# A change to a kernel

A Trainium2 kernel in raw Bass. Each change is traced through the code before it is run; then its result is given, and at the end why.

## The inputs

From the reference program:

~~~python
D_MODEL = 1024
BATCH = 1
SEQ = 128
DEPTH = 1
DEC_BATCH = 1
DEC_SEQ = 1024
PAST_LEN = 128
GRID_W = 64
FOURIER_GROUPS = 4
FOURIER_WIDTH = D_MODEL // 4
FOURIER_GROUP_DIM = FOURIER_WIDTH // FOURIER_GROUPS
POOL_WINDOWS = (2, 4, 8, 16)
POOL_WIDTH = D_MODEL // 4
POOL_GROUP_DIM = POOL_WIDTH // len(POOL_WINDOWS)
MLSTM_HEADS = 4
MLSTM_WIDTH = D_MODEL // 2
MLSTM_HEAD_DIM = MLSTM_WIDTH // MLSTM_HEADS
MLSTM_CHUNK = 64
N_DIR = 2
N_BRANCH = 3
N_GATE_COLS = N_DIR * 2 * MLSTM_HEADS
D_FF = -(-8 * D_MODEL // (3 * 256)) * 256
IN_WIDTHS = (FOURIER_WIDTH, POOL_WIDTH, MLSTM_WIDTH, MLSTM_WIDTH, MLSTM_WIDTH, MLSTM_WIDTH, N_GATE_COLS, N_BRANCH * D_MODEL)
IN_SPLITS = tuple(sum(IN_WIDTHS[:i + 1]) for i in range(len(IN_WIDTHS) - 1))
D_IN = sum(IN_WIDTHS)
RMS_EPS = 1e-6
POS_BASE = 10000.0
kernel_name = 'hybrid_fourier_pool_mlstm_flow_step'
_drawn_inputs = setup_inputs
def setup_inputs(seed: int = 0) -> dict:
    key = jax.random.key(seed)
    ks = jax.random.split(key, 20)
    H, DH = MLSTM_HEADS, MLSTM_HEAD_DIM
    nrm = jax.random.normal
    gate_base = jnp.stack([jnp.zeros((H,), jnp.float32), jnp.linspace(3.0, 6.0, H, dtype=jnp.float32)])
    return {
        'x_prompt': nrm(ks[0], (BATCH, SEQ, D_MODEL), jnp.float32),
        'x_sample': nrm(ks[1], (DEC_BATCH, DEC_SEQ, D_MODEL), jnp.float32),
        'state_C': 0.3 * nrm(ks[2], (DEC_BATCH, DEPTH, N_DIR, H, DH, DH), jnp.float32),
        'state_n': 0.3 * nrm(ks[3], (DEC_BATCH, DEPTH, N_DIR, H, DH), jnp.float32),
        'state_m': nrm(ks[4], (DEC_BATCH, DEPTH, N_DIR, H), jnp.float32),
        'c': nrm(ks[5], (DEC_BATCH, D_MODEL), jnp.float32),
        'c_ctx': nrm(ks[6], (D_MODEL,), jnp.float32),
        'w_ada': 0.5 * D_MODEL ** -0.5 * nrm(ks[7], (DEPTH, D_MODEL, 6 * D_MODEL), jnp.float32),
        'b_ada': 0.02 * nrm(ks[8], (DEPTH, 6 * D_MODEL), jnp.float32),
        'norm_g': 1.0 + 0.05 * nrm(ks[9], (DEPTH, 4, D_MODEL), jnp.float32),
        'w_in': D_MODEL ** -0.5 * nrm(ks[10], (DEPTH, D_MODEL, D_IN), jnp.float32),
        'b_gate': gate_base[None, None] + 0.1 * nrm(ks[11], (DEPTH, N_DIR, 2, H), jnp.float32),
        'w_proj_f': FOURIER_WIDTH ** -0.5 * nrm(ks[12], (DEPTH, FOURIER_WIDTH, D_MODEL), jnp.float32),
        'w_pool': POOL_GROUP_DIM ** -0.5 * nrm(ks[13], (DEPTH, len(POOL_WINDOWS), POOL_GROUP_DIM, POOL_GROUP_DIM), jnp.float32),
        'pool_scale': 1.0 + 0.1 * nrm(ks[14], (DEPTH, POOL_WIDTH), jnp.float32),
        'w_proj_p': POOL_WIDTH ** -0.5 * nrm(ks[15], (DEPTH, POOL_WIDTH, D_MODEL), jnp.float32),
        'w_proj_m': MLSTM_WIDTH ** -0.5 * nrm(ks[16], (DEPTH, MLSTM_WIDTH, D_MODEL), jnp.float32),
        'w_out': D_MODEL ** -0.5 * nrm(ks[17], (DEPTH, D_MODEL, D_MODEL), jnp.float32),
        'w_ffn_in': D_MODEL ** -0.5 * nrm(ks[18], (DEPTH, D_MODEL, 2 * D_FF), jnp.float32),
        'w_ffn_out': D_FF ** -0.5 * nrm(ks[19], (DEPTH, D_FF, D_MODEL), jnp.float32),
    }
def setup_inputs(seed=0):
    import zlib
    import numpy as np
    out = dict(_drawn_inputs(seed))
    spreads = {}
    factors = {'pool_scale': 4.319, 'state_C': 2.851, 'state_m': 2.821}
    for name, (base, spread) in spreads.items():
        noise = np.random.default_rng([zlib.crc32(name.encode()), seed]).standard_normal(out[name].shape)
        drawn = base * np.exp(spread * noise) if base else spread * noise
        out[name] = __import__('jax').numpy.asarray(drawn.astype(out[name].dtype))
    for name, factor in factors.items():
        out[name] = (out[name] * factor).astype(out[name].dtype)
    return out
~~~

## The kernel

This version passes the check below. Parts that the changes do not touch are left out, as marked.

~~~python
from contextlib import ExitStack
import concourse.bass as bass
import numpy as np
from concourse import mybir
F32 = mybir.dt.float32
F32R = mybir.dt.float32r
ACT = mybir.ActivationFunctionType
ALU = mybir.AluOpType
AX = mybir.AxisListType
P = 128
D = 1024
KT = D // P
LAT, CTX = 1024, 128
T = LAT + CTX
NT = T // P
GW = 384
NG = T // GW
GRID_W = 64
FW = 256
GD = 64
MW = 512
H, DH = 4, 128
NGC = 16
DFF = 2816
FT = DFF // P
WINDOWS = (2, 4, 8, 16)
EPS = 1e-6
RAW, SPL = 4, 4
NEG = -1e30
NJ = NT * H
C1 = DH + 1
# ... lines 32 to 40 left out
AHEAD = 3
ZA_UNITS = 4
ZI_G = Z1_UNITS
# ... lines 44 to 46 left out
U_ZB = U_F + F_UNITS
U_E = U_ZB + Z2_UNITS - ZA_UNITS
ZI_T = ZI_G + 1
ZI_P = ZI_T + ZA_UNITS
ZI_M = ZI_P + 4
ZI_C = ZI_M + 2 * (LAT // P)
ZI_H = ZI_C + 2
Z_COUNT = Z1_UNITS + 1 + Z2_UNITS
assert ZI_H + 2 == Z_COUNT
# ... lines 56 to 68 stand in the diff
CB = {}
# ... lines 70 to 72 left out
    CB[_name] = slice(_at, _at + _w)
    _at += _w
CB_W, CB_EARLY = _at, CB["sum2"].stop
# ... lines 76 to 123 left out
def build(nc, x_prompt, x_sample, state_C, state_n, state_m, vectors, w_ada, w_stream, b_gate, w_pool,
          k_base, k_cst, k_dft, y_prompt, y_sample, new_C, new_n, new_m):
    z_dram = nc.dram_tensor("z_scratch", (Z1_UNITS + Z2_UNITS, P, T), F32).ap()
    mix_dram = nc.dram_tensor("mix_scratch", (KT, P, T), F32).ap()
    kv_dram = nc.dram_tensor("kv_scratch", (NT, P, 2 * MW), F32).ap()
    x_dram = nc.dram_tensor("x_scratch", (KT, P, T), F32).ap()
    g_dram = nc.dram_tensor("g_scratch", (2 * NT, H * P), F32).ap()
    h_dram = nc.dram_tensor("h_scratch", (2 * NT, P, MW), F32).ap()
    with ExitStack() as top:
        def sb(stack, name, shape, dt=F32):
            return stack.enter_context(nc.sbuf_tensor(name, shape, dt))
        def sem(name):
            return top.enter_context(nc.semaphore(name))
        bank = [top.enter_context(nc.psum_tensor(f"bank{i}", [P, 512], F32)) for i in range(8)]
# ... lines 138 to 141 left out
        ident, ones = base[:, 0:P], base[:, P:2 * P]
# ... lines 143 to 148 left out
        eps = sb(top, "eps", [P, 1])
# ... lines 150 to 157 stand in the diff
        gz = sb(s1, "gz", [P, T])
        z_st = sb(s1, "z_st", [P, 2, T])
# ... lines 160 to 162 left out
        h_hi = sb(s1, "h_hi", [P, KT, T], F32R)
# ... lines 164 to 166 left out
        h_lo = sb(s1, "h_lo", [P, KT, T], F32R)
        s2 = ExitStack()
# ... lines 169 to 174 left out
        s2 = ExitStack()
# ... lines 176 to 188 left out
        s2 = ExitStack()
        st_lat = sb(s2, "st_lat", [P, 2, H, C1])
        st_ctx = sb(s2, "st_ctx", [P, 2, H, C1])
# ... lines 192 to 199 left out
        lf, absf, lse, cum, al, mtok, mprev, mnew, gneg, em, sdec, wst, carry, blast, mlast = (
            gate(n) for n in ("lf", "absf", "lse", "cum", "al", "mtok", "mprev", "mnew", "gneg", "em", "sdec",
                              "wst", "carry", "blast", "mlast"))
# ... lines 203 to 206 left out
        s2p = ExitStack()
        m_st = sb(s2p, "m_st", [P, 2, GW])
# ... lines 209 to 214 stand in the diff
        v_sb = sb(s2m, "v_sb", [P, 2, H, C1])
# ... lines 216 to 251 stand in the diff
        s_whi, s_wlo, s_unit = sem("w_hi_ready"), sem("w_lo_ready"), sem("unit_multiplied")
        s_base, s_early = sem("base_landed"), sem("early_constants_landed")
        s_arow, s_aturn, s_cz = sem("ada_row_ready"), sem("ada_turned"), sem("c_zeroed")
        s_const, s_rows, s_vec, s_vecc, s_cpad = (sem(n) for n in ("const_landed", "rows_landed", "vec_transposed",
# ... lines 256 to 267 left out
        s_zmm, s_zev = sem("z_multiplied"), sem("z_evacuated")
        s_zst = [sem(f"z_stored{i}") for i in range(2)]
        s_zt = [sem(f"zt_landed{i}") for i in range(3)]
        s_spill, s_back = sem("x_spilled"), sem("x_back")
# ... lines 272 to 284 left out
        s_qk, s_int, s_iev, s_t, s_e, s_p, s_wv, s_intra, s_kvm, s_num, s_den, s_hd, s_cup = (
            sem(n) for n in ("scores_ready", "inter_ready", "inter_evacuated", "logw_ready", "expw_ready",
                             "probs_ready", "wv_ready", "intra_ready", "kv_ready", "num_ready", "den_chain",
# ... lines 288 to 297 stand in the diff
        s_mg = [sem(f"merge_landed{i}") for i in range(MG)]
        s_sg = sem("merge_sigmoid_ready")
        s_ym, s_ya, s_yh, s_yl = (sem(n) for n in ("branches_gated", "y_summed", "y_high", "y_low"))
        s_e2e = sem("out_evacuated")
        s_sa, s_ff, s_fh, s_fl = (sem(n) for n in ("silu_a_ready", "f_ready", "f_high", "f_low"))
        s_foe = sem("ffn_out_evacuated")
# ... lines 304 to 310 stand in the diff
                 ("FI", (0, 6, 11)), ("FO", 0),
                 ("FI", (1, 0, 2)), ("ST", "o0"), ("FI", (1, 2, 4)), ("OT", 0), ("FI", (1, 4, 6)), ("ST", "x2"),
# ... lines 313 to 318 stand in the diff
                ("FO", 0): (("HN", "x1"), ("SQ", "o0")), ("FI", (1, 2, 4)): (("X", "o0"),),
                ("FI", (1, 4, 6)): (("SQ", "x2"),), ("FO", 1): (("HN", "x2"), ("SQ", "o1")),
# ... lines 321 to 391 left out
        def mm3(pe, out, a_hi, a_lo, b_hi, b_lo, start, stop):
            pe.matmul(out, a_hi, b_hi, start=start, stop=False)
            pe.matmul(out, a_hi, b_lo, start=False, stop=False)
            return pe.matmul(out, a_lo, b_hi, start=False, stop=stop)
# ... lines 396 to 399 left out
        def ktile(k):
            return slice(k * P, (k + 1) * P)
# ... lines 402 to 409 left out
        def chunk(i, d):
# ... lines 411 to 416 stand in the diff
            return a[:, d, c] if isinstance(c, int) else a[:, d, bass.ds(c, 1), :].rearrange("p a h -> p (a h)")
        def z_number(zi, shift):
# ... lines 419 to 423 left out
        def _(sp):
# ... lines 425 to 441 left out
            for n in range(ADA_FIRST):
# ... lines 443 to 449 stand in the diff
                    sp.wait_ge(s_unit, i * 12 + (n0 - RAW + 1))
                    load(n0 % RAW, w_stream[bass.ds(i * RAW + u, 1)])
                    if first and u == 0:
                        sp.wait_ge(s_unit, n0 + 1 - RAW + 1)
# ... lines 454 to 485 left out
        def _(pe):
# ... lines 487 to 548 left out
            def z_part(zi, zi0, shift, b, first=False):
                if b == 0:
                    if shift is None:
# ... lines 552 to 566 stand in the diff
                for b in range(NG):
                    z_part(zi, zi0, None, b, first)
# ... lines 569 to 582 left out
                        ada_turn(ADA_UNITS // ADA_G - 1, 1)
# ... lines 584 to 590 stand in the diff
# ... lines 591 to 723 left out
            def ml_state(i, d):
# ... lines 725 to 729 left out
                m.then_inc(s_kvm, 1)
            def ml_step(i, d, st, first, zi, zi0):
                z_part(zi, zi0, SHIFT_B, 0)
                ml_scores(i, d, st, first)
                z_part(zi, zi0, SHIFT_B, 1)
# ... lines 735 to 766 stand in the diff
                pooling_and_gates()
                mlstm()
# ... lines 769 to 776 stand in the diff
                    if not (first and c0 < 2):
                        pe.wait_ge(s_ym, c * 3 + (3 * KT * g - 3))
                    for b, ks in enumerate(((0, 1), (2, 3), (4, 5, 6, 7))):
                        for k in ks:
# ... lines 781 to 792 stand in the diff
                return sum(s == "ST" for s, _ in ORDER[:at])
            def e2(which):
# ... lines 795 to 819 left out
                def turn(i, first):
                    for u in range(4):
                        unit_ready(i * 4 + (n0 + u))
                        if not (first and g == 0):
                            if u % 2 == 0:
                                pe.wait_ge(s_sa, i * 2 + (FT * g + u // 2 - 1))
                            else:
                                pe.wait_ge(s_ff, i * 2 + (FT * g + u // 2 - 1))
                        for k in range(KT):
                            if first and u == 0:
                                pe.wait_ge(s_nl, KT * number["HN", f"x{g}"] + k + 1)
                            wh, wl = W((n0 + u) % SPL, k)
                            m = mm3(pe, bank[u][:, 0:GW], wh, wl, h2_hi[:, k, :], h2_lo[:, k, :], k == 0,
                                    k == KT - 1)
                        m.then_inc(s_unit, 1)
# ... lines 835 to 897 left out
        def _(act):
# ... lines 899 to 940 left out
            def hn_piece(which, j):
# ... lines 942 to 954 left out
                for a, b, col in halves(g):
                    act.activation(t[:, a:b], t[:, a:b], ACT.Identity, bias=shift[:, j, col:col + 1],
                                   scale=scale[:, j, col:col + 1]).then_inc(s_nf, 1)
                act.wait_ge(s_nf, nf)
                act.copy(h2_hi[:, j], t).then_inc(s_nh, 1)
# ... lines 960 to 966 stand in the diff
                else:
# ... lines 968 to 975 stand in the diff
            def z_unit(zi, zi0, shift, scale=1.0):
                split(z_number(zi, shift) + AHEAD, z_number(zi0, shift) + AHEAD)
                for b in range(NG):
                    z_evac(zi, zi0, shift, b, scale)
            def project():
# ... lines 981 to 986 left out
                for b in range(NG):
                    if b == NG - 1:
# ... lines 989 to 995 stand in the diff
                    act.wait_ge(s_aturn, blk - 1)
                act.copy(ada_row[:, blk % 2], bank[5 + blk % 2][:, :]).then_inc(s_arow, 1)
            def t_tile(c):
                act.wait_ge(s_tmm, 4 * c + 1)
                act.copy(ab_hi[:, c], bank[4][:, :]).then_inc(s_tact, 1)
# ... lines 1001 to 1009 left out
            def pool_b(g):
                for j in range(2):
# ... lines 1012 to 1015 left out
                    act.activation(m_st[:, x % 2, 0:GW], bank[6 + j][:, 0:GW], ACT.Copy,
                                   scale=vec[:, V_PSC + j:V_PSC + j + 1]).then_inc(s_mev, 1)
            def mixers():
                for part in range(NG * ZA_UNITS):
# ... lines 1020 to 1026 stand in the diff
                    split(U_F + i + AHEAD, U_F + i + AHEAD)
                act.wait_ge(s_kvst, 16 * NT)
                for j in range(2):
                    act.wait_ge(s_fmm, 2 * j + 1)
                    act.copy(f_st[:, j, 0:LAT // 2], bank[j][:, :]).then_inc(s_fev, 1)
# ... lines 1032 to 1038 left out
                for what in GATE_PHASE:
# ... lines 1040 to 1049 left out
                    elif what == "G1":
                        act.wait_ge(s_gd, GD_ABS)
                        act.activation(lse[:].rearrange(flat), absf[:].rearrange(flat), ACT.Exp, scale=-1.0).then_inc(s_ga, 1)
                        act.wait_ge(s_ga, 1)
                        act.activation(lse[:].rearrange(flat), lse[:].rearrange(flat), ACT.Ln, bias=1.0).then_inc(s_ga, 1)
                    elif what == "G7":
                        act.wait_ge(s_gd, GD_LOGS)
# ... lines 1057 to 1069 stand in the diff
                    zi = ZI_H + part // NG
# ... lines 1071 to 1090 stand in the diff
                split(zi + (SHIFT_B + AHEAD), zi0 + SHIFT_B + AHEAD)
# ... lines 1092 to 1094 left out
                act.copy(sdec_now[:, d], grow(sdec, d, c)).then_inc(s_sn, 1)
# ... lines 1096 to 1105 left out
                z_evac(zi, zi0, SHIFT_B, 2)
            def mx_piece(g, k):
# ... lines 1108 to 1120 stand in the diff
                        if kind in act_pieces:
# ... lines 1122 to 1124 left out
            def mg_load(g, c):
# ... lines 1126 to 1128 left out
                act.dma_start(mg[:, c % MG], merge[c, :, :, g * GW:(g + 1) * GW]).then_inc(s_mg[c % MG], 16)
            def e1(which):
                g, c_from, c_to = which
# ... lines 1132 to 1142 stand in the diff
                for c in range(c_from, c_to):
                    n = U_E + g * E_UNITS + c
                    split(n + AHEAD, n + AHEAD)
                    act.wait_ge(s_mg[c % MG], 16 * (mg_uses(g, c) + 1))
# ... lines 1147 to 1154 stand in the diff
                        pieces(("E1", which), c - c_from, c_to - c_from)
# ... lines 1156 to 1158 left out
            def yhigh(g, c):
                act.wait_ge(s_ya, 2 * (KT * g + c + 1))
                act.copy(yy_hi[:, c], ya[:, c % 2]).then_inc(s_yh, 1)
            def e2(which):
                g, c_from, c_to = which
                if g and c_from == 0:
                    wait_x(act, f"y{g - 1}")
# ... lines 1166 to 1171 stand in the diff
            def fi(which):
                g, t_from, t_to = which
                n0 = U_FF + g * FF_UNITS
                if g and t_from == 0:
                    act.wait_ge(s_unit, f_unit(g, 0))
# ... lines 1177 to 1179 left out
                def turn(i, first):
                    for u in range(4):
                        split(i * 4 + (n0 + u + AHEAD), n0 + u + AHEAD)
                        if u % 2 == 0:
                            continue
                        if ("FI", which) in WITH:
                            pieces(("FI", which), 2 * (i - t_from) + u // 2, 2 * (t_to - t_from))
                        p = u // 2
                        act.wait_ge(s_unit, i * 4 + (n0 + 2 * p + 1))
                        if not (first and g == 0):
                            act.wait_ge(s_ff, i * 2 + (FT * g + p - 1))
                        act.activation(sa[:, p], bank[2 * p][:, 0:GW], ACT.Silu).then_inc(s_sa, 1)
                        if not (first and p == 0):
                            high(i * 2 + (p - 1), (p - 1) % 2)
# ... lines 1194 to 1209 left out
                def turn(i):
                    for c in range(4):
                        for part in range(3):
                            u = 3 * c + part
                            if n0 + 12 * i + u + AHEAD < U_END:
                                split(i * 12 + (n0 + u + AHEAD), n0 + u + AHEAD)
                        act.wait_ge(s_unit, n0 + 12 * i + 3 * (c + 1))
                        act.copy(y2[:, i * 4 + c], bank[4 + c % 2][:, 0:GW]).then_inc(s_foe, 1)
                        pieces(("FO", g), i * 4 + c, KT)
                turn(0)
                turn(1)
            def ot(g):
                for x in range(6):
                    xx = 6 * g + x
                    act.wait_ge(s_ot, xx + 1)
                    if xx >= 2:
# ... lines 1226 to 1232 stand in the diff
                elif stage == "MIX":
# ... lines 1234 to 1238 left out
        def _(dve):
# ... lines 1240 to 1457 left out
            def ml_step(i, d, st, first, n, n0):
# ... lines 1459 to 1494 left out
                dve.tensor_tensor(num[:, d, :, 0:DH], num[:, d, :, 0:DH], last(den[:, d], DH),
                                  ALU.mult).then_inc(s_hd, 1)
                dve.wait_ge(s_kvm, x + 1)
                for h in range(H):
                    m = dve.scalar_tensor_tensor(st[:, d, h], st[:, d, h], gcol(carry, d, c, h),
# ... lines 1500 to 1544 stand in the diff
                        dve_pieces[kind](w, j)
# ... lines 1546 to 1550 left out
            def e1(which):
                g, c_from, c_to = which
                for c in range(c_from, c_to):
                    n = U_E + g * E_UNITS + c
                    split(n + AHEAD, n + AHEAD)
                    dve.wait_ge(s_unit, n + 1)
# ... lines 1557 to 1559 left out
                        dve.wait_ge(s_yl, x - 1)
# ... lines 1561 to 1567 stand in the diff
                    if c < KT - 1:
# ... lines 1569 to 1587 left out
                def turn(i, first):
                    for u in range(4):
                        split(i * 4 + (n0 + u + AHEAD), n0 + u + AHEAD)
                        if u % 2 == 0:
                            continue
                        if ("FI", which) in WITH:
                            pieces(("FI", which), 2 * (i - t_from) + u // 2, 2 * (t_to - t_from))
                        p = u // 2
                        dve.wait_ge(s_unit, i * 4 + (n0 + 2 * p + 2))
                        dve.wait_ge(s_sa, i * 2 + (FT * g + p + 1))
                        if not (first and g == 0):
                            dve.wait_ge(s_fl, i * 2 + (FT * g + p - 1))
                        dve.tensor_tensor(ff[:, p], sa[:, p], bank[2 * p + 1][:, 0:GW], ALU.mult).then_inc(s_ff, 1)
                        if not (first and p == 0):
                            low(i * 2 + (p - 1), (p - 1) % 2)
# ... lines 1603 to 1631 left out
            def start():
# ... lines 1633 to 1648 left out
                for g in range(NG):
                    r = slice(g * GW, (g + 1) * GW)
                    for k in range(KT + 2):
                        if k < KT and k % 2 == 0:
                            h_full(dve, g, k, s_hf)
                        if k >= 2:
# ... lines 1655 to 1661 stand in the diff
# ... lines 1662 to 1667 left out
        def _(pool):
# ... lines 1669 to 1730 left out
            def ml_load(i, d, first):
                c = chunk(i, d)
                if not first:
                    pool.wait_ge(s_kvm, i * 2 + d - 1)
                t = bass.ds(c * P, P)
                pool.dma_start(q_sb[:, d], z_dram[4:8, :, t].rearrange("a p t -> p a t")).then_inc(s_ld[d], 16)
                pool.dma_start(k_sb[:, d], z_dram[8:12, :, t].rearrange("a p t -> p a t")).then_inc(s_ld[d], 16)
                kv = one(kv_dram[bass.ds(c, 1)])
                pool.dma_start(kt_sb[:, d], kv[:, 0:MW]).then_inc(s_ld[d], 16)
                pool.dma_start(v_sb[:, d, :, 0:DH], kv[:, MW:2 * MW].rearrange("p (h e) -> p h e", h=H)).then_inc(s_ld[d], 16)
                if not first:
                    ml_load_g(i, d)
            def ml_store(i, d):
                pool.wait_ge(s_hd, i * 2 + d + 1)
                pool.dma_start(one(h_dram[bass.ds(chunk(i, d) + NT * d, 1)]).rearrange("p (h e) -> p h e", h=H),
                               num[:, d, :, 0:DH]).then_inc(s_hst[d], 16)
# ... lines 1747 to 1749 left out
            pool.dma_start(g_dram.rearrange("a (h t) -> (a h) t", h=H), g_rows[:, :]).then_inc(s_gst, 16)
# ... lines 1751 to 1800 stand in the diff
# ... lines 1801 to 1853 left out
    base, cst, dft = shape_constants()
# ... lines 1855 to 1869 left out
~~~

## The check

Each version is built for the chip and then run in the instruction-level simulator with its race detector on. The run must end, and the outputs must be finite and agree with the reference within bounds. A version can fail by a data race, a semaphore race, a deadlock, NaN or inf, wrong values, a read of memory that it has not written, or a refusal by the build. The simulator fills memory that was never written with NaN and refuses most reads of bytes that still belong to an earlier tile. The race detector takes semaphore waits and drains, with what follows from them, as order. Queue order serves between TensorE's matmuls and transposes, except in the row-tile case below; on another engine it does not order a compute instruction's write after an earlier compute instruction's read, whatever the distance. It also counts as data races, when nothing orders them, two engines on one PSUM bank and 32-partition quadrant, reads included; two matmuls from different row tiles of one tiling mode into one bank and quadrant; and two Pool instructions in which different Q7 cores both read or both write the same 16 partitions, the cores being counted from each operand's start partition. A wait on an engine's compute instruction covers its earlier compute instructions. Most reads of SBUF or PSUM bytes last written under another tensor's name are refused, padding included.

## Change 1, to the kernel above

~~~diff
--- before.py
+++ after.py
@@ -56,13 +56,15 @@
 SHIFT_A, SHIFT_B = ADA_UNITS, ADA_UNITS + F_UNITS
 assert Z1_UNITS * 2 == ADA_UNITS - ADA_FIRST
 TURNED = {0: 0, 1: 1, 3: 2, 4: 3, 6: 4, 7: 5, 9: 6, 10: 7, 11: 8}
-HM_TILES = ((), (0, 1), (2, 3), (4, 5), (6, 7), (8,))
+HM_TILES = (3, 4, 2, 5, 1, 6, 0, 7, 8)
+HM_FIRST = 5
+HM_AFTER = (7, 8)
 GATE_PHASE = ("Pa0", "z", "Pb0", "Pa1", "z", "Pb1", "Pa2", "z", "Pb2", "z", "G1", "z", "G2", "z", "G3", "z", "G4",
               "z", "G5", "z", "G6", "z", "z", "z", "G7")
 E_UNITS = 2 * KT
 U_FF = U_E + NG * E_UNITS
 FO_K = (8, 7, 7)
-MG, MX = 3, 3
+MG, MX = 3, 2
 FF_UNITS = 2 * FT + len(FO_K) * KT
 U_END = U_FF + NG * FF_UNITS
 V_C, V_CTX, V_BADA, V_NORM, V_PSC, V_ROWS = 0, 8, 16, 64, 96, 98
@@ -150,8 +152,14 @@
         acc = sb(top, "acc", [P, GW])
         rstd = sb(top, "rstd", [P, GW])
         s1 = ExitStack()
-        cst = sb(s1, "cst", [P, CB_W])
-        K = {n: cst[:, s] for n, s in CB.items()}
+        cst = sb(s1, "cst", [P, CB["pool"].start])
+        s1h = ExitStack()
+        hf_sb = sb(s1h, "hf_sb", [P, 2, 2, MW])
+        s1h.close()
+        cst_p = sb(s1, "cst_p", [P, CB_W - CB["pool"].start])
+        K = {n: cst[:, s] for n, s in CB.items() if n not in ("pool", "cb")}
+        for n in ("pool", "cb"):
+            K[n] = cst_p[:, CB[n].start - CB["pool"].start:CB[n].stop - CB["pool"].start]
         s1r = ExitStack()
         rstd1 = sb(s1r, "rstd1", [P, T])
         s1r.close()
@@ -209,6 +217,7 @@
         pT = sb(s2p, "pT", [P, 2, GW])
         s2p.close()
         s2m = ExitStack()
+        num = sb(s2m, "num", [P, 2, H, C1])
         q_sb = sb(s2m, "q_sb", [P, 2, H, P])
         k_sb = sb(s2m, "k_sb", [P, 2, H, P])
         kt_sb = sb(s2m, "kt_sb", [P, 2, MW])
@@ -216,36 +225,36 @@
         g_sb = sb(s2m, "g_sb", [P, 2, H, P])
         ew = sb(s2m, "ew", [P, 2, H, P])
         wv = sb(s2m, "wv", [P, 2, H, C1])
-        num = sb(s2m, "num", [P, 2, H, C1])
+        sb(s2m, "o_pad", [P, 944])
+        o_sb = sb(s2m, "o_sb", [P, 2, H, P])
         s2m.close()
-        hf_sb = sb(s2, "hf_sb", [P, 3, 2, MW])
-        o_sb = sb(s2, "o_sb", [P, 3, H, P])
-        hs = sb(s2, "hs", [P, 3, MW])
-        ho = sb(s2, "ho", [P, 3, H, P])
         s2.close()
         s1.close()
         s3 = ExitStack()
-        xT2 = sb(s3, "xT2", [P, KT, T])
         y2 = sb(s3, "y2", [P, KT, GW])
         h2_hi = sb(s3, "h2_hi", [P, KT, GW], F32R)
         h2_lo = sb(s3, "h2_lo", [P, KT, GW], F32R)
         tmp3 = sb(s3, "tmp3", [P, 4, GW])
         s3a = ExitStack()
-        mx_hi = sb(s3a, "mx_hi", [P, KT, GW], F32R)
-        mx_lo = sb(s3a, "mx_lo", [P, KT, GW], F32R)
         mg = sb(s3a, "mg", [P, MG, 3, GW])
         ya = sb(s3a, "ya", [P, 2, GW])
         yb = sb(s3a, "yb", [P, 2, GW])
         yy_hi = sb(s3a, "yy_hi", [P, KT, GW], F32R)
         yy_lo = sb(s3a, "yy_lo", [P, KT, GW], F32R)
-        acc_x = sb(s3a, "acc_x", [P, GW])
-        rstd_x = sb(s3a, "rstd_x", [P, GW])
-        mx_in = sb(s3a, "mx_in", [P, MX, GW])
         s3a.close()
-        o_st = sb(s3, "o_st", [P, 2, 512])
+        f_hi = sb(s3, "f_hi", [P, FT, GW], F32R)
         sa = sb(s3, "sa", [P, 2, GW])
         ff = sb(s3, "ff", [P, 2, GW])
-        f_hi = sb(s3, "f_hi", [P, FT, GW], F32R)
+        o_st = sb(s3, "o_st", [P, 2, 512])
+        sb(s3, "f_pad", [P, 128])
+        xT2 = sb(s3, "xT2", [P, KT, T])
+        s3c = ExitStack()
+        mx_hi = sb(s3c, "mx_hi", [P, KT, GW], F32R)
+        mx_lo = sb(s3c, "mx_lo", [P, KT, GW], F32R)
+        mx_in = sb(s3c, "mx_in", [P, MX, GW])
+        acc_x = sb(s3c, "acc_x", [P, GW])
+        rstd_x = sb(s3c, "rstd_x", [P, GW])
+        s3c.close()
         f_lo = sb(s3, "f_lo", [P, FT, GW], F32R)
         s3.close()
         s_raw = [sem(f"raw_landed{i}") for i in range(RAW)]
@@ -288,10 +297,10 @@
                              "h_ready", "state_updated"))
         s_sn = sem("decays_ready")
         s_hst = [sem(f"h_stored{i}") for i in range(2)]
-        s_hl = [sem(f"h_landed{i}") for i in range(3)]
-        s_ol = [sem(f"o_landed{i}") for i in range(3)]
-        s_hs, s_ht, s_ho, s_so = sem("h_summed"), sem("h_transposed"), sem("h_gated"), sem("o_sigmoid_ready")
-        s_host = [sem(f"hm_stored{i}") for i in range(3)]
+        s_hl = [sem(f"h_landed{i}") for i in range(2)]
+        s_ol = [sem(f"o_landed{i}") for i in range(2)]
+        s_hs, s_ht, s_ho = sem("h_summed"), sem("h_transposed"), sem("h_gated")
+        s_host = [sem(f"hm_stored{i}") for i in range(2)]
         s_new = sem("new_state_stored")
         s_mx = [sem(f"mx_landed{i}") for i in range(MX)]
         s_mxh, s_mxl = sem("mx_high"), sem("mx_low")
@@ -304,7 +313,7 @@
         s_ot, s_oe = sem("out_transposed"), sem("out_staged")
         s_ost = [sem(f"out_stored{i}") for i in range(2)]
         ORDER = [("START", None), ("MIX", None),
-                 ("MX", 0), ("E1", (0, 0, 8)), ("E2", (0, 0, 8)), ("E1", (1, 0, 1)), ("ST", "y0"), ("E1", (1, 1, 8)),
+                 ("E1", (0, 0, 8)), ("E2", (0, 0, 8)), ("E1", (1, 0, 1)), ("ST", "y0"), ("E1", (1, 1, 8)),
                  ("E2", (1, 0, 4)), ("E2", (1, 4, 8)), ("E1", (2, 0, 2)), ("ST", "x0"), ("ST", "y1"),
                  ("E1", (2, 2, 8)), ("E2", (2, 0, 8)),
                  ("FI", (0, 0, 2)), ("ST", "y2"), ("FI", (0, 2, 4)), ("FI", (0, 4, 6)), ("ST", "x1"),
@@ -313,6 +322,7 @@
                  ("FI", (1, 6, 11)), ("FO", 1),
                  ("FI", (2, 0, 2)), ("ST", "o1"), ("FI", (2, 2, 4)), ("OT", 1), ("FI", (2, 4, 11)), ("FO", 2),
                  ("ST", "o2"), ("X", "o2"), ("OT", 2)]
+        MX_PARTS = ((), (0, 1), (2, 3), (4, 5), (6,), (7,))
         WITH = {("E2", (0, 0, 8)): (("MX", 1), ("SQ", "y0")), ("E1", (1, 1, 8)): (("X", "y0"),),
                 ("E2", (1, 0, 4)): (("MX", 2), ("SQ", "x0")), ("E2", (1, 4, 8)): (("SQ", "y1"),),
                 ("E1", (2, 2, 8)): (("X", "y1"),), ("E2", (2, 0, 8)): (("HN", "x0"), ("SQ", "y2")), ("FI", (0, 2, 4)): (("X", "y2"),), ("FI", (0, 4, 6)): (("SQ", "x1"),),
@@ -411,6 +421,12 @@
             if isinstance(i, int) and i == NT - 1:
                 return i
             return i if d == 0 else i * -1 + (NT - 2)
+        def hm_turned(x):
+            n = x - (2 * HM_FIRST + 1)
+            return n if n >= 0 else None
+        def hm_summed(x):
+            n = x - 2 * HM_FIRST
+            return n if n >= 0 else None
         def gcol(a, d, c, h):
             return a[:, d, :, h][:, c:c + 1] if isinstance(c, int) else a[:, d, :, h][:, bass.ds(c, 1)]
         def grow(a, d, c):
@@ -443,7 +459,8 @@
                 if n >= RAW:
                     sp.wait_ge(s_unit, n - RAW + 1)
                 load(n % RAW, w_ada[n:n + 1])
-            sp.dma_start(cst[:, CB_EARLY:], k_cst[:, CB_EARLY:]).then_inc(s_const, 16)
+            sp.dma_start(cst[:, CB_EARLY:], k_cst[:, CB_EARLY:CB["pool"].start]).then_inc(s_const, 16)
+            sp.dma_start(cst_p[:], k_cst[:, CB["pool"].start:]).then_inc(s_const, 16)
             def z1_turn(i, first):
                 for u in range(RAW):
                     n0 = ADA_FIRST + 3 * u
@@ -552,15 +569,14 @@
                         pe.wait_ge(s_wlo, zi + 1)
                     else:
                         unit_ready(z_number(zi, shift))
-                j = 3 * zi0 + b
-                if not (first and j < 4):
-                    pe.wait_ge(s_zev, zi * 3 + b - 3)
+                if not (first and zi0 == 0):
+                    pe.wait_ge(s_zev, zi * 3 + b - 2)
                 for k in range(KT):
                     if first and zi0 == 0:
                         pe.wait_ge(s_hlo, KT * b + k + 1)
                     wh, wl = W(z_number(zi0, shift) % SPL, k)
                     r = slice(b * GW, (b + 1) * GW)
-                    m = mm3(pe, bank[j % 4][:, 0:GW], wh, wl, h_hi[:, k, r], h_lo[:, k, r], k == 0, k == KT - 1)
+                    m = mm3(pe, bank[b][:, 0:GW], wh, wl, h_hi[:, k, r], h_lo[:, k, r], k == 0, k == KT - 1)
                 m.then_inc(s_unit if b == NG - 1 else s_zmm, 1)
             def z_unit(zi, zi0, first, i):
                 blk = ADA_FIRST // ADA_G + zi0 // 2
@@ -584,7 +600,7 @@
             def t_tile(c):
                 pe.wait_ge(s_zt[0], 16 * (c + 1))
                 if c == 0:
-                    pe.wait_ge(s_const, 16)
+                    pe.wait_ge(s_const, 32)
                     pe.wait_ge(s_mod, 2)
                 if c:
                     pe.wait_ge(s_tact, 2 * c)
@@ -735,32 +751,29 @@
                 ml_values(i, d)
                 z_part(zi, zi0, SHIFT_B, 2)
                 ml_state(i, d)
+                n = hm_turned(2 * i + d)
+                if n is not None:
+                    h_turn(n)
+            def h_turn(n):
+                pe.wait_ge(s_hs, n + 1)
+                if n:
+                    pe.wait_ge(s_ho, n)
+                for h in range(H):
+                    m = pe.transpose(bank[3][:, ktile(h)], hf_sb[:, n % 2, 0, ktile(h)], ident)
+                m.then_inc(s_ht, 1)
             def mlstm():
-                def turn(t, first):
-                    for s in range(2):
-                        for d in range(2):
-                            ml_step(t * 2 + s, d, st_lat, first and s == 0, t * 4 + (ZI_M + 2 * s + d),
-                                    ZI_M + 2 * s + d)
                 pe.wait_ge(s_st0, 64)
                 pe.wait_ge(s_set, 3)
-                turn(0, True)
-                with pe.Fori(1, (NT - 1) // 2) as t:
-                    turn(t, False)
+                for i in range(NT - 1):
+                    for d in range(2):
+                        ml_step(i, d, st_lat, i == 0, ZI_M + 2 * i + d, ZI_M + 2 * i + d)
                 for d in range(2):
                     ml_step(NT - 1, d, st_ctx, False, ZI_C + d, ZI_C + d)
             def hm():
                 for part in range(2 * NG):
                     z_part(ZI_H + part // NG, ZI_H + part // NG, SHIFT_B, part % NG)
-                    if part == 0:
-                        pe.wait_ge(s_num, 2 * NT)
-                        pe.wait_ge(s_cup, 2 * NT)
-                    for c in HM_TILES[part]:
-                        pe.wait_ge(s_hs, c + 1)
-                        if c >= 3:
-                            pe.wait_ge(s_ho, c - 2)
-                        for h in range(H):
-                            m = pe.transpose(bank[5 + c % 3][:, ktile(h)], hs[:, c % 3, ktile(h)], ident)
-                        m.then_inc(s_ht, 1)
+                    if part < len(HM_AFTER):
+                        h_turn(HM_AFTER[part])
             def mixers():
                 token_major()
                 fourier()
@@ -769,8 +782,6 @@
                 hm()
             def e1(which):
                 g, c_from, c_to = which
-                if g == 0:
-                    pe.wait_ge(s_zev, 3 * Z_COUNT)
                 def one(c, c0, first):
                     n = c + (U_E + g * E_UNITS)
                     unit_ready(n)
@@ -781,12 +792,15 @@
                             if c == 0:
                                 pe.wait_ge(s_mxl, KT * g + k + 1)
                             wh, wl = W((U_E + c0) % SPL, k)
-                            m = mm3(pe, bank[3 * (c0 % 2) + b][:, 0:GW], wh, wl, mx_hi[:, k, :], mx_lo[:, k, :],
+                            m = mm3(pe, bank[3 - 3 * (c0 % 2) + b][:, 0:GW], wh, wl, mx_hi[:, k, :], mx_lo[:, k, :],
                                     k == ks[0], k == ks[-1])
                     m.then_inc(s_unit, 1)
                 for c in range(c_from, c_to):
+                    if g == 0 and c == 0:
+                        pe.wait_ge(s_ho, NT)
+                        pe.wait_ge(s_cup, 2 * NT)
                     if g == 0 and c == 1:
-                        pe.wait_ge(s_ho, NT)
+                        pe.wait_ge(s_zev, 3 * Z_COUNT)
                     one(c, c, g == 0)
             def stats_before(stage, which):
                 at = ORDER.index((stage, which))
@@ -960,7 +974,7 @@
             def hn(which):
                 for j in range(KT):
                     hn_piece(which, j)
-            def z_evac(zi, zi0, shift, b, scale=1.0):
+            def z_evac(zi, zi0, shift, b, scale=1.0, func=ACT.Copy):
                 z, z0 = (zi, zi0) if zi0 < ZI_G else (z_row(zi), z_row(zi0))
                 if b == NG - 1:
                     act.wait_ge(s_unit, z_number(zi, shift) + 1)
@@ -968,8 +982,8 @@
                     act.wait_ge(s_zmm, zi * 2 + (b + 1))
                 if b == 0 and z0 >= 2:
                     act.wait_ge(s_zst[z0 % 2], 16 * (z // 2) if isinstance(z, int) else (z - z0) * 8 + 16 * (z0 // 2))
-                act.activation(z_st[:, z0 % 2, b * GW:(b + 1) * GW], bank[(3 * zi0 + b) % 4][:, 0:GW],
-                               ACT.Copy, scale=scale).then_inc(s_zev, 1)
+                act.activation(z_st[:, z0 % 2, b * GW:(b + 1) * GW], bank[b][:, 0:GW], func,
+                               scale=scale).then_inc(s_zev, 1)
                 if b == NG - 1:
                     act.wait_ge(s_zev, zi * 3 + 3)
                     act.dma_start(z_dram[bass.ds(z, 1)].rearrange("a p n -> (a p) n"), z_st[:, z0 % 2]).then_inc(s_zst[z0 % 2], 16)
@@ -989,7 +1003,7 @@
                         act.wait_ge(s_unit, U_G + 1)
                     else:
                         act.wait_ge(s_zmm, 2 * ZI_G + b + 1)
-                    act.copy(gz[:, b * GW:(b + 1) * GW], bank[(3 * ZI_G + b) % 4][:, 0:GW]).then_inc(s_zev, 1)
+                    act.copy(gz[:, b * GW:(b + 1) * GW], bank[b][:, 0:GW]).then_inc(s_zev, 1)
             def ada_out(blk, n):
                 act.wait_ge(s_unit, n + 1)
                 if blk >= 2:
@@ -1020,7 +1034,7 @@
                     zi = ZI_T + part // NG
                     if part % NG == 0:
                         split(zi + SHIFT_A + AHEAD, zi + SHIFT_A + AHEAD)
-                    z_evac(zi, zi, SHIFT_A, part % NG)
+                    z_evac(zi, zi, SHIFT_A, part % NG, func=ACT.Sigmoid)
                     if part in TURNED:
                         t_tile(TURNED[part])
                 for i in range(F_UNITS):
@@ -1057,13 +1071,9 @@
                         for a in (em, sdec, wst, carry):
                             act.activation(a[:].rearrange(flat), a[:].rearrange(flat), ACT.Exp).then_inc(s_ga, 1)
                         act.wait_ge(s_ga, 6)
-                def turn(t):
-                    for s in range(2):
-                        for d in range(2):
-                            ml_step(t * 2 + s, d, t * 4 + (ZI_M + 2 * s + d), ZI_M + 2 * s + d)
-                turn(0)
-                with act.Fori(1, (NT - 1) // 2) as t:
-                    turn(t)
+                for i in range(NT - 1):
+                    for d in range(2):
+                        ml_step(i, d, ZI_M + 2 * i + d, ZI_M + 2 * i + d)
                 for d in range(2):
                     ml_step(NT - 1, d, ZI_C + d, ZI_C + d)
                 for part in range(2 * NG):
@@ -1071,20 +1081,9 @@
                     if part % NG == 0:
                         split(zi + SHIFT_B + AHEAD, zi + SHIFT_B + AHEAD)
                     z_evac(zi, zi, SHIFT_B, part % NG)
-                    for c in HM_TILES[part]:
-                        act.wait_ge(s_ol[c % 3], 16 * (c // 3 + 1))
-                        act.activation(o_sb[:, c % 3].rearrange("p h t -> p (h t)"),
-                                       o_sb[:, c % 3].rearrange("p h t -> p (h t)"), ACT.Sigmoid).then_inc(s_so, 1)
-                    for c in HM_TILES[part + 1] if part + 1 < len(HM_TILES) else ():
-                        o_load(c)
-            def o_load(c):
-                if c == 0:
-                    act.wait_ge(s_hst[0], 16 * NT)
-                    act.wait_ge(s_hst[1], 16 * NT)
-                if c >= 3:
-                    act.wait_ge(s_ho, c - 2)
-                act.dma_start(o_sb[:, c % 3],
-                              z_dram[16:20, :, c * P:(c + 1) * P].rearrange("a p t -> p a t")).then_inc(s_ol[c % 3], 16)
+                    if part:
+                        for k in MX_PARTS[part]:
+                            mx_piece(0, k)
             def ml_step(i, d, zi, zi0):
                 x = i * 2 + d
                 c = chunk(i, d)
@@ -1108,13 +1107,10 @@
                 x = KT * g + k
                 act.wait_ge(s_mx[x % MX], 16 * (x // MX + 1))
                 if x == 0:
-                    act.wait_ge(s_unit, U_E)
+                    act.wait_ge(s_kvm, 2 * NT)
                 if g and k == 0:
                     act.wait_ge(s_unit, e_unit(g - 1, KT))
                 act.copy(mx_hi[:, k], mx_in[:, x % MX]).then_inc(s_mxh, 1)
-            def mx(g):
-                for k in range(KT):
-                    mx_piece(g, k)
             def pieces(stage, i, n):
                 for kind, w in WITH.get(stage, ()):
                     for j in piece_range(kind, i, n):
@@ -1132,11 +1128,10 @@
                 if g and c_from == 0:
                     act.wait_ge(s_unit, e_unit(g, 0))
                 if g == 0 and c_from == 0:
-                    for u in range(3):
-                        act.wait_ge(s_host[u], 16 * NT // 3)
-                    act.wait_ge(s_new, 80)
                     for u in range(2):
                         act.wait_ge(s_zst[u], 8 * (Z_COUNT - 1))
+                    act.wait_ge(s_host[0], 16 * 5)
+                    act.wait_ge(s_host[1], 16 * 4)
                 if c_from == 0:
                     for c in range(MG):
                         mg_load(g, c)
@@ -1147,8 +1142,6 @@
                     act.activation(mg[:, c % MG], mg[:, c % MG], ACT.Sigmoid).then_inc(s_sg, 1)
                     if 1 <= c <= KT - MG:
                         mg_load(g, c - 1 + MG)
-                    if g == 0:
-                        act.dma_start(xT2[:, c], x_dram[c]).then_inc(s_back, 16)
                     if c:
                         yhigh(g, c - 1)
                     if c < KT - 1:
@@ -1166,6 +1159,10 @@
                 for c in range(c_from, c_to):
                     n = U_E + g * E_UNITS + KT + c
                     split(n + AHEAD, n + AHEAD)
+                    if g == 0:
+                        if c == 0:
+                            act.wait_ge(s_new, 80)
+                        act.dma_start(xT2[:, c], x_dram[c]).then_inc(s_back, 16)
                     act.wait_ge(s_unit, n + 1)
                     act.copy(y2[:, c], bank[6 + c % 2][:, 0:GW]).then_inc(s_e2e, 1)
                     pieces(("E2", which), c - c_from, c_to - c_from)
@@ -1226,7 +1223,7 @@
                         act.wait_ge(s_ost[x % 2], 16 * (xx // 2))
                     act.copy(o_st[:, x % 2], bank[4 + x % 4][:, :]).then_inc(s_oe, 1)
             silu_vectors()
-            stages = {"ST": stat, "HN": hn, "MX": mx, "E1": e1, "E2": e2, "FI": fi, "FO": fo, "OT": ot}
+            stages = {"ST": stat, "HN": hn, "E1": e1, "E2": e2, "FI": fi, "FO": fo, "OT": ot}
             for stage, w in ORDER:
                 if stage == "START":
                     start()
@@ -1500,45 +1497,49 @@
                                                  bank[5 + h // 2][:, C1 * (h % 2):C1 * (h % 2 + 1)], ALU.mult,
                                                  ALU.add)
                 m.then_inc(s_cup, 1)
+                turned, summed = hm_turned(x), hm_summed(x)
+                if turned is not None:
+                    h_gate(turned)
+                if summed is not None:
+                    h_sum(summed)
+            def h_sum(n):
+                out = hf_sb[:, n % 2, 0]
+                if n == NT - 1:
+                    dve.wait_ge(s_ht, n - 1)
+                    dve.wait_ge(s_hd, 2 * NT)
+                    dve.tensor_tensor(out.rearrange("p (h e) -> p h e", h=H), num[:, 0, :, 0:DH], num[:, 1, :, 0:DH],
+                                      ALU.add).then_inc(s_hs, 1)
+                else:
+                    dve.wait_ge(s_hl[n % 2], 16 * (n // 2 + 1))
+                    dve.tensor_tensor(out, out, hf_sb[:, n % 2, 1], ALU.add).then_inc(s_hs, 1)
+            def h_gate(n):
+                dve.wait_ge(s_ht, n + 1)
+                dve.wait_ge(s_ol[n % 2], 16 * (n // 2 + 1))
+                o = o_sb[:, n % 2].rearrange("p h t -> p (h t)")
+                dve.tensor_tensor(o, o, bank[3][:, :], ALU.mult).then_inc(s_ho, 1)
             def mlstm():
-                def turn(t, first):
-                    for s in range(2):
-                        for d in range(2):
-                            n0 = ZI_M + SHIFT_B + AHEAD + 2 * s + d
-                            ml_step(t * 2 + s, d, st_lat, first and s == 0, t * 4 + n0, n0)
                 dve.wait_ge(s_ga, 6)
                 dve.wait_ge(s_st0, 64)
-                turn(0, True)
-                with dve.Fori(1, (NT - 1) // 2) as t:
-                    turn(t, False)
+                for i in range(NT - 1):
+                    for d in range(2):
+                        n = ZI_M + SHIFT_B + AHEAD + 2 * i + d
+                        ml_step(i, d, st_lat, i == 0, n, n)
                 for d in range(2):
                     n = ZI_C + SHIFT_B + AHEAD + d
                     ml_step(NT - 1, d, st_ctx, False, n, n)
+                h_sum(NT - 1)
                 for part in range(2 * NG):
                     if part % NG == 0:
                         n = ZI_H + SHIFT_B + AHEAD + part // NG
                         split(n, n)
-                    tiles = HM_TILES[part]
-                    for c in tiles:
-                        dve.wait_ge(s_hl[c % 3], 16 * (c // 3 + 1))
-                        if c >= 3:
-                            dve.wait_ge(s_ht, c - 2)
-                        dve.tensor_tensor(hs[:, c % 3], hf_sb[:, c % 3, 0], hf_sb[:, c % 3, 1], ALU.add).then_inc(s_hs, 1)
-                    for c in tiles:
-                        dve.wait_ge(s_ht, c + 1)
-                        dve.wait_ge(s_so, c + 1)
-                        if c >= 3:
-                            dve.wait_ge(s_host[c % 3], 16 * (c // 3))
-                        dve.tensor_tensor(ho[:, c % 3].rearrange("p h t -> p (h t)"),
-                                          o_sb[:, c % 3].rearrange("p h t -> p (h t)"), bank[5 + c % 3][:, :],
-                                          ALU.mult).then_inc(s_ho, 1)
+                    if part < len(HM_AFTER):
+                        h_gate(HM_AFTER[part])
+                    for k in MX_PARTS[part]:
+                        mx_piece(0, k)
             def mx_piece(g, k):
                 dve.wait_ge(s_mxh, KT * g + k + 1)
                 dve.tensor_tensor(mx_lo[:, k], mx_in[:, (KT * g + k) % MX], mx_hi[:, k].bitcast(F32),
                                   ALU.subtract).then_inc(s_mxl, 1)
-            def mx(g):
-                for k in range(KT):
-                    mx_piece(g, k)
             def pieces(stage, i, n):
                 for kind, w in WITH.get(stage, ()):
                     for j in piece_range(kind, i, n):
@@ -1561,7 +1562,7 @@
                     for b in range(3):
                         if b and x:
                             dve.wait_ge(s_ya, 2 * (x - 1) + b)
-                        dve.tensor_tensor(yb[:, b - 1] if b else ya[:, c % 2], mg[:, c % MG, b], bank[3 * (c % 2) + b][:, 0:GW],
+                        dve.tensor_tensor(yb[:, b - 1] if b else ya[:, c % 2], mg[:, c % MG, b], bank[3 - 3 * (c % 2) + b][:, 0:GW],
                                           ALU.mult).then_inc(s_ym, 1)
                     if c:
                         ylow(g, c - 1)
@@ -1655,7 +1656,7 @@
                             dve.wait_ge(s_hh, KT * g + k - 1)
                             dve.tensor_tensor(h_lo[:, k - 2, r], xn[:, k - 2, r], h_hi[:, k - 2, r].bitcast(F32),
                                               ALU.subtract).then_inc(s_hlo, 1)
-            stages = {"ST": stat, "HN": hn, "X": xstage, "MX": mx, "E1": e1, "E2": e2, "FI": fi, "FO": fo}
+            stages = {"ST": stat, "HN": hn, "X": xstage, "E1": e1, "E2": e2, "FI": fi, "FO": fo}
             for stage, w in ORDER:
                 if stage == "START":
                     start()
@@ -1751,50 +1752,55 @@
             pool.wait_ge(s_gst, 16)
             for d in range(2):
                 ml_load_g(0, d)
-            with pool.Fori(1, NT - 1) as i:
-                for d in range(2):
-                    ml_store(i - 1, d)
-                    ml_load(i, d, False)
-            for d in range(2):
-                ml_store(NT - 2, d)
-                ml_load(NT - 1, d, False)
-            for d in range(2):
-                ml_store(NT - 1, d)
-                pool.wait_ge(s_cup, 2 * NT - 1 + d)
-                pool.dma_start(new_C[0, 0, d].rearrange("h k v -> k h v"), st_ctx[:, d, :, 0:DH]).then_inc(s_new, 16)
-                pool.dma_start(new_n[0, 0, d].rearrange("h k -> k h"), st_ctx[:, d, :, DH], allow_slow_non_contiguous=True).then_inc(s_new, 16)
-            pool.dma_start(new_m[0], mnew[0:1, :, NT - 1]).then_inc(s_new, 16)
-            pool.wait_ge(s_hst[0], 16 * NT)
-            pool.wait_ge(s_hst[1], 16 * NT)
             both = h_dram.rearrange("(d c) p n -> c p d n", d=2)
-            def hm_load(c):
-                if c >= 3:
-                    pool.wait_ge(s_hs, c - 2)
-                pool.dma_start(hf_sb[:, c % 3], both[c]).then_inc(s_hl[c % 3], 16)
-            def hm_store(c):
-                pool.wait_ge(s_ho, c + 1)
-                pool.dma_start(mix_dram[4:8, :, c * P:(c + 1) * P].rearrange("a p t -> p a t"), ho[:, c % 3]).then_inc(s_host[c % 3], 16)
+            def hm_load(n):
+                c = HM_TILES[n]
+                t = slice(c * P, (c + 1) * P)
+                if c < NT - 1:
+                    if n >= 2:
+                        pool.wait_ge(s_ht, n - 1)
+                    pool.dma_start(hf_sb[:, n % 2], both[c]).then_inc(s_hl[n % 2], 16)
+                if n >= 2:
+                    pool.wait_ge(s_host[n % 2], 16 * (n // 2))
+                pool.dma_start(o_sb[:, n % 2], z_dram[16:20, :, t].rearrange("a p t -> p a t")).then_inc(s_ol[n % 2], 16)
+            def hm_store(n):
+                c = HM_TILES[n]
+                pool.wait_ge(s_ho, n + 1)
+                pool.dma_start(mix_dram[4:8, :, c * P:(c + 1) * P].rearrange("a p t -> p a t"), o_sb[:, n % 2]).then_inc(s_host[n % 2], 16)
             def mx_load(x):
                 g, k = divmod(x, KT)
                 if x >= MX:
                     pool.wait_ge(s_mxl, x - MX + 1)
                 pool.dma_start(mx_in[:, x % MX], mix_dram[k, :, g * GW:(g + 1) * GW]).then_inc(s_mx[x % MX], 16)
-            for c in range(3):
-                hm_load(c)
+            for i in range(1, NT):
+                for d in range(2):
+                    ml_store(i - 1, d)
+                    ml_load(i, d, False)
+                if i >= HM_FIRST:
+                    n = 2 * (i - HM_FIRST)
+                    for d in range(2):
+                        pool.wait_ge(s_hst[d], 16 * i)
+                    for m in range(n, n + 2):
+                        if m >= 2:
+                            hm_store(m - 2)
+                        hm_load(m)
+            hm_store(NT - 3)
+            hm_load(NT - 1)
+            pool.wait_ge(s_kvm, 2 * NT)
             for k in range(MX):
                 mx_load(k)
-            for c in range(NT):
-                hm_store(c)
-                if c + 3 < NT:
-                    hm_load(c + 3)
-            pool.wait_ge(s_new, 80)
-            pool.wait_ge(s_unit, U_E)
-            for u in range(3):
-                pool.wait_ge(s_host[u], 16)
+            hm_store(NT - 2)
+            hm_store(NT - 1)
+            pool.wait_ge(s_host[0], 16 * 4)
             for k in range(MX, KT):
                 mx_load(k)
-            for u in range(3):
-                pool.wait_ge(s_host[u], 16 * NT // 3)
+            for d in range(2):
+                pool.wait_ge(s_cup, 2 * NT - 1 + d)
+                pool.dma_start(new_C[0, 0, d].rearrange("h k v -> k h v"), st_ctx[:, d, :, 0:DH]).then_inc(s_new, 16)
+                pool.dma_start(new_n[0, 0, d].rearrange("h k -> k h"), st_ctx[:, d, :, DH], allow_slow_non_contiguous=True).then_inc(s_new, 16)
+            pool.dma_start(new_m[0], mnew[0:1, :, NT - 1]).then_inc(s_new, 16)
+            for u in range(2):
+                pool.wait_ge(s_host[u], 16 * (5 - u))
             def e1(which):
                 g, c_from, c_to = which
                 for c in range(c_from, c_to):
~~~

### Trace

1. The diff in order.
   - Constants: `HM_TILES` becomes a permutation, `HM_FIRST = 5`, `MX` 3 to 2.
   - Memory: `cst` splits into `cst` and `cst_p`. `hf_sb` shares `cst_p`'s start. `num` leads `s2m`, and `o_pad` and `o_sb` end it. `s3` is reordered with `s3c`.
   - Semaphores: `s_hl`, `s_ol`, `s_host` drop to two slots; `s_so` goes.
   - `ORDER` loses `("MX", 0)`; `MX_PARTS` appears.
   - SP: two constant DMAs, total 32.
   - PE: z on banks 0 to 2, `h_turn` on bank 3, E1 banks swapped by parity, mLSTM loops unrolled.
   - ACT: Sigmoid in `z_evac`, `mx_piece(0, k)` in the tail, `xT2` load moved to E2.
   - DVE: `h_sum`, `h_gate`. Pool: tile loads and stores interleaved with the recurrence.

2. z banks. Does `pe.wait_ge(s_zev, zi * 3 + b - 2)` cover the reuse? Bank b was last read by evacuation number 3(zi-1)+b+1 = 3zi+b-2. At zi=1, b=0 the wait is 1; at zi=44, b=2 it is 132, the last part of zi=43. ACT evacuates from `bank[b]`, `gz` included. The slack falls from four parts to three. In the mLSTM, PE part b of step x+1 needs ACT's part b of step x, which precedes ACT's step x+1, so no cycle forms there.

3. Bank 3. `h_turn(n)` waits `s_hs >= n+1` and `s_ho >= n`; `h_gate(n)` waits `s_ht >= n+1` before reading. Transposes of n and n+1 are therefore separated by the DVE read. z no longer uses this bank. Earlier Fourier use of banks lies in lines left out; at the last A unit zi=20 the old index 60%4 gives banks 0,1,2, the same as now.

4. Tile readiness. Forward does chunk i and backward 7-i. For n=0,1 (tiles 3,4), forward ends at i=3,4 and backward at 4,3. Pool at i=5 waits `s_hst[d] >= 80`, stores 0 to 4 of both directions. At i=6 tiles 2,5 need step 5, and the wait is 96. At i=8 tiles 0,7 need step 7, and the wait is 128. Tile 8 is summed directly from `num[:, 0]` and `num[:, 1]` after `s_hd >= 18`, so the missing `ml_store(8, d)` is not needed. The `h_dram` view `(d c)` gives rows c and c+9, matching `chunk + NT*d`.

5. Could Pool, DVE and PE lock? DVE x=10 runs `h_sum(0)`; x=11 runs `h_gate(0)` then `h_sum(1)`. PE at x=11 runs `h_turn(0)`. Pool at i=6 issues both `ml_load(6, d)` before `hm_store(0)`, so x=12 can proceed. `hm_store(1)` needs `s_ho` 2, given at x=12 before `h_sum(2)`, whose load is already issued. At i=8, `hm_store(5)` needs the gate at x=16, whose load precedes it. `hm_store(6)` needs x=17. `h_turn(7)` and `h_turn(8)` fall in parts 0 and 1, with `h_gate(7)` and `h_gate(8)` in the same parts. No cycle.

6. Slots. `hm_load(n)` waits `s_ht >= n-1`, transpose n-2 complete; that also follows DVE's read of half 1 through `s_hs`. `h_sum(8)` waits `s_ht >= 7`, transpose 6, slot 0. The `o_sb` reload waits `s_host[n%2] >= 16*(n//2)`; n=8 gives 64, stores 0,2,4,6. The Trainium skill's DMA page says only the full count proves landing, and every wait here is a full count.

7. Gate values. ZI_T=17 to 20 map to rows 16 to 19, the rows loaded into `o_sb`. Sigmoid is now applied on evacuation, and the later in-place one is gone: applied once. Is the DRAM row landed when Pool reads? ACT's evacuation of rows 20 and 21 waits 160 on each `s_zst`, covering rows 18 and 19; Pool's `s_hst` wait descends from ACT work after that.

8. `mix_dram`. Group 0 reads columns 0:384, tiles 0,1,2, which are n=6,4,2, all slot 0. `s_host[0] >= 64` had already held before store 8 was issued, so store 8 cannot fake it. Before group 1 Pool waits 80 and 64, five and four stores.

9. `mx_in` with two slots: `mx_load(x)` waits `s_mxl >= x-1`, piece x-2 split. Tail pieces 0,1 in part 1 follow `h_gate(8)` on DVE, and Pool's `hm_store(8)` precedes `mx_load(2)`. ACT part 2 then waits for loads 2,3, which need `s_mxl` 1,2. It drains. The later Pool loads are left out.

10. Memory. `s3a` is 13824+6144+24576 = 44544 bytes; `f_hi`+`sa`+`ff`+`o_st`+`f_pad` is 33792+10240+512 = 44544. So `xT2` clears both. `s3c` is 30720 bytes, while q through `o_pad` is 28736+3776 = 32512, which can hold it between `num` and `o_sb`. Absolute bases are left out. The first writes there wait `s_kvm` 18, after all uses of q, k, kt, v, g, ew and wv. `f_lo` overlays `s3c`, as before it overlaid the same names, and is written after the last E1.

11. `xT2` loads wait `s_new` 80 for `st_ctx` and, through E1, `s_host` 80/64, hence `num`'s last read. `mg` loads follow the last `z_evac`, so `h_hi` and `h_lo` are finished, and the `s_zst` waits cover `z_st`.

12. E1 banks. c=0 takes 3,4,5, after `s_ho` 9 and `s_cup` 18; c=1 takes 0,1,2, after `s_zev` 135. DVE reads `3 - 3*(c%2) + b`, matching PE. For c>=2, `s_ym` 3c-3 covers c-2. FI's first banks come after E2, which needed every `s_yl`.

13. `hf_sb` over `cst_p`: the load comes after five recurrence steps. Whether `cb` is read inside the recurrence, and whether 8192 bytes reach past `gz`, sits in lines left out. The printed PE wait for constants rises to 32. The total space also cannot be formed.

14. No printed line fails. The riskiest access is the `hf_sb` DMA over retired constants, closed as far as printed by `pool.wait_ge(s_hst[d], 16 * i)`. The forecast is a pass, with residual risk in hidden overlays.

Verdict before the run: it passes the check (chance of passing: 75 in 100).

### Result

The version passed the check. It also gave the right result on a Trainium2 chip.

## Why change 1 passed

A near version failed with a data race:

~~~text
PsumBankConflict: PSUM bank conflict (core 0): DVE READ(bank0) and the earlier PE WRITE(bank0) both use PSUM bank 0, partitions 0-31, and nothing orders them: the earlier instruction is PE instruction #4114 and engine DVE is only synchronized with PE instructions through #4108.
Prior Instruction I-4595 :  PE Matmult out=[dt.float32@bank0_set:[[512, 128], [1, 384]]] in=[dt.float32r@mx_hi_set+384:[[3072, 128], [1, 384]], dt.float32r@w_lo_set+3200:[[4096, 128], [1, 128]]] start_tensor_calc=False stop_tensor_calc=True tile_size=(128, 128) tile_position=(0, 0) 
[cut]
~~~

From that version to this one:

~~~diff
--- before.py
+++ after.py
@@ -1563,5 +1563,5 @@
                         if b and x:
                             dve.wait_ge(s_ya, 2 * (x - 1) + b)
-                        dve.tensor_tensor(yb[:, b - 1] if b else ya[:, c % 2], mg[:, c % MG, b], bank[3 * (c % 2) + b][:, 0:GW],
+                        dve.tensor_tensor(yb[:, b - 1] if b else ya[:, c % 2], mg[:, c % MG, b], bank[3 - 3 * (c % 2) + b][:, 0:GW],
                                           ALU.mult).then_inc(s_ym, 1)
                     if c:
~~~

The easiest place to break is the E1 bank swap, because PE and DVE each compute the bank separately. PE writes `bank[3 - 3 * (c0 % 2) + b]`, so c=0 takes banks 3 to 5 and c=1 takes banks 0 to 2. DVE multiplies from `bank[3 - 3 * (c % 2) + b]` after `dve.wait_ge(s_unit, n + 1)`, which covers exactly unit c. For c of 2 and above, PE's wait `3c - 3` covers DVE's reads of unit c-2, which used the same three banks.

The near version kept `bank[3 * (c % 2) + b]` on DVE alone. At c=0, DVE then reads banks 0 to 2 while PE, free to run on under `first and c0 < 2`, writes them for c=1. The message fits: DVE is ordered through PE #4108, likely the end of unit 0. #4114 is six later and writes bank 0 from `mx_hi_set+384`, which is k=1, with `stop_tensor_calc=True`: the sixth matmul of c=1, b=0, likely. The units are not named.

The deciding rule, one PSUM bank and quadrant for one engine at a time unless ordered, comes from the check and the message. The Trainium skill's PSUM page gives the same hazard as a hardware error. The near version on a chip: not run.

The trace in hindsight. The forecast was right. Step 12 decided it: it matched DVE's bank index to PE's and found that `3c-3` covers unit c-2.

Step 10 is false where it says "as before it overlaid the same names". Before the change, `o_st`, `sa`, `ff` and `f_hi` took 44032 bytes of the old `s3a` span, so `f_lo` began in the last 512 bytes of `yb` and covered `yy_hi`, `yy_lo`, `acc_x`, `rstd_x` and `mx_in`. It now starts on `mx_hi` and `mx_lo`.

Steps 10 and 13 left absolute bases, the total space and the last reads of `cb` open, and steps 3 and 9 rested partly on left-out Fourier and Pool lines. The pass settles these for the check.

To carry over. When a change renumbers PSUM banks by loop parity, compare the producer's and the consumer's bank formulas for both parities, then check that the consumer's wait covers the unit that wrote that bank.
